# A change to a kernel

A Trainium2 kernel in Tile for eight cores. Each change is traced through the code before it is run; then its result is given, and at the end why.

## The inputs

From the reference program:

~~~python
D_MODEL = 2048
BATCH = 1
SEQ = 256
DEPTH = 1
GRID_W = 64
CTX_LEN = 256
EPS = 1e-6
POOL_GROUPS = 4
POOL_WINDOWS = (2, 4, 8, 16)
POOL_W = D_MODEL // 2
POOL_GC = POOL_W // POOL_GROUPS
POOL_OUT = D_MODEL // POOL_GROUPS
FOUR_GROUPS = 4
FOUR_W = D_MODEL // 2
FOUR_GC = FOUR_W // FOUR_GROUPS
D_SSD = D_MODEL
HEAD_DIM = 64
SSD_HEADS = D_SSD // HEAD_DIM
SSD_GROUPS = 4
HEADS_PER_GROUP = SSD_HEADS // SSD_GROUPS
D_STATE = 128
CONV_W = 5
CHUNK = 128
D_FF = ((8 * D_MODEL // 3 + 255) // 256) * 256
XBC = D_SSD + 2 * SSD_GROUPS * D_STATE
SSD_IN = XBC + 2 * SSD_HEADS
Z_OFF = SSD_IN
POOL_OFF = Z_OFF + D_SSD
FOUR_OFF = POOL_OFF + POOL_W
GATE_OFF = FOUR_OFF + FOUR_W
N_IN = GATE_OFF + 3 * D_MODEL
kernel_name = "hybrid_pool_fourier_ssd_prefix_dit"
_drawn_inputs = setup_float32
def setup_float32(seed: int = 0) -> dict:
    key = jax.random.key(0)
    ks = jax.random.split(key, 26)
    f32 = jnp.float32
    nrm = lambda k, shape, s: jax.random.normal(k, shape, f32) * s
    dt0 = jnp.exp(jax.random.uniform(ks[12], (DEPTH, 2, SSD_HEADS), f32, math.log(1e-3), math.log(1e-1)))
    return {
        "x": nrm(ks[0], (BATCH, SEQ, D_MODEL), 1.0),
        "c": nrm(ks[1], (BATCH, D_MODEL), 1.0),
        "ctx": nrm(ks[2], (BATCH, CTX_LEN, D_MODEL), 1.0),
        "c_ctx": nrm(ks[3], (D_MODEL,), 1.0),
        "w_ada": nrm(ks[4], (DEPTH, D_MODEL, 6 * D_MODEL), 0.5 * D_MODEL ** -0.5),
        "b_ada": nrm(ks[5], (DEPTH, 6 * D_MODEL), 0.01),
        "norm_mix_w": 1.0 + nrm(ks[6], (DEPTH, D_MODEL), 0.05),
        "norm_ffn_w": 1.0 + nrm(ks[7], (DEPTH, D_MODEL), 0.05),
        "w_in": nrm(ks[8], (DEPTH, D_MODEL, N_IN), D_MODEL ** -0.5),
        "conv_w": nrm(ks[9], (DEPTH, CONV_W, XBC), CONV_W ** -0.5),
        "conv_b": nrm(ks[10], (DEPTH, XBC), 0.01),
        "a_log": jnp.log(jax.random.uniform(ks[11], (DEPTH, 2, SSD_HEADS), f32, 1.0, 16.0)),
        "dt_bias": dt0 + jnp.log(-jnp.expm1(-dt0)),
        "d_skip": 1.0 + nrm(ks[13], (DEPTH, SSD_HEADS), 0.1),
        "ssd_norm_w": 1.0 + nrm(ks[14], (DEPTH, D_SSD), 0.05),
        "w_ssd_out": nrm(ks[15], (DEPTH, D_SSD, D_MODEL), D_SSD ** -0.5),
        "w_pool": nrm(ks[16], (DEPTH, POOL_GROUPS, POOL_GC, POOL_OUT), POOL_GC ** -0.5),
        "pool_scale": 1.0 + nrm(ks[17], (DEPTH, D_MODEL), 0.05),
        "w_fourier": nrm(ks[18], (DEPTH, FOUR_W, D_MODEL), FOUR_W ** -0.5),
        "w_out": nrm(ks[19], (DEPTH, D_MODEL, D_MODEL), D_MODEL ** -0.5),
        "w_ffn_gate": nrm(ks[20], (DEPTH, D_MODEL, D_FF), D_MODEL ** -0.5),
        "w_ffn_up": nrm(ks[21], (DEPTH, D_MODEL, D_FF), D_MODEL ** -0.5),
        "w_ffn_down": nrm(ks[22], (DEPTH, D_FF, D_MODEL), D_FF ** -0.5),
        "final_norm_w": 1.0 + nrm(ks[23], (D_MODEL,), 0.05),
    }
def setup_float32(seed=0):
    import zlib
    import numpy as np
    out = dict(_drawn_inputs(seed))
    spreads = {}
    factors = {'ctx': 5.477,
     'c_ctx': 5.234,
     'b_ada': 4.558,
     'norm_mix_w': 3.438,
     'norm_ffn_w': 3.723,
     'conv_b': 59.61,
     'd_skip': 200.0,
     'ssd_norm_w': 23.834,
     'pool_scale': 6.794}
    for name, (base, spread) in spreads.items():
        noise = np.random.default_rng([zlib.crc32(name.encode()), seed]).standard_normal(out[name].shape)
        drawn = base * np.exp(spread * noise) if base else spread * noise
        out[name] = __import__('jax').numpy.asarray(drawn.astype(out[name].dtype))
    for name, factor in factors.items():
        out[name] = (out[name] * factor).astype(out[name].dtype)
    return out
def setup_inputs():
    return {k: jnp.asarray(v).astype(jnp.bfloat16) for k, v in setup_float32(0).items()}
~~~

## The kernel

This version passes the check below. Parts that the changes do not touch are left out, as marked.

~~~python
import numpy as np
import ml_dtypes
from concourse import mybir
import concourse.bass as bass
BF = mybir.dt.bfloat16
F32 = mybir.dt.float32
ACT = mybir.ActivationFunctionType
ALU = mybir.AluOpType
ET = mybir.EngineType
RG = [list(range(8))]
EPS = 1e-6
CORE = ("core_a", "core_b", "hbm")
def input_shard_spec():
    return {
        "w_ssd_out": (None, None, CORE),
        "w_fourier": (None, None, CORE),
        "w_out": (None, None, CORE),
        "w_ffn_gate": (None, None, CORE),
        "w_ffn_up": (None, None, CORE),
        "w_ffn_down": (None, CORE, None),
    }
def _box(n, w):
    i = np.arange(n)
    lo = np.clip(i - w // 2, 0, n)
    hi = np.clip(i + (w - w // 2), 0, n)
    m = np.zeros((n, n))
    for r in range(n):
        m[r, lo[r]:hi[r]] = 1.0 / (hi[r] - lo[r])
    return m
def _constants():
    b16 = ml_dtypes.bfloat16
    t = np.arange(128)
    U = (t[:, None] <= t[None, :]).astype(np.float32)
    L = (t[:, None] >= t[None, :]).astype(np.float32)
    tri = np.concatenate([U, np.ones((128, 128), np.float32), L], axis=1).astype(b16)
    a = 2 * np.pi * np.outer(np.arange(256), np.arange(256)) / 256
    C, S = np.cos(a) / 16, np.sin(a) / 16
# ... lines 38 to 48 left out
    selc = np.zeros((128, 8), np.float32)
# ... lines 50 to 52 left out
    return tri, np.eye(128).astype(b16), kc, cc, selc.astype(b16)
def bc(ap, axis, shape):
    return ap.unsqueeze(axis).to_broadcast(shape)
def kernel(tc, ins, outs):
    nc = tc.nc
    PE, V, A, G = nc.tensor, nc.vector, nc.scalar, nc.gpsimd
# ... lines 59 to 63 left out
    grpG = nc.gpsimd.partition_id() // 2
# ... lines 65 to 68 left out
    def after(later, earlier, why):
        tc.add_manual_dep(later.ins, earlier.ins.name, mybir.DependencyInfo(mybir.DependencyClass.Sync, mybir.DependencyReason.DATA), reason=why)
# ... lines 71 to 84 left out
    with tc.tile_pool(name="big", bufs=1) as big, tc.tile_pool(name="sm", bufs=1) as sm, \
            tc.tile_pool(name="ps", bufs=8, space=bass.MemoryType.PSUM) as pp, \
            tc.manual_schedule(engines={ET.PE, ET.SP, ET.DVE, ET.Activation, ET.Pool}):
        def B(name, shape, off, dt=BF):
            return big.tile(shape, dt, name=name, offset=off)
        def T(name, shape, dt=BF, tag=None):
            return sm.tile(shape, dt, name=name, tag=tag or name)
        def PS(name, shape, dt=F32):
            return pp.tile(shape, dt, name=name, tag="bank")
        def mm(o, l, r, start=False, stop=False):
            return PE.matmul(o, l, r, start=start, stop=stop, skip_group_check=True)
# ... lines 96 to 124 left out
        nc.scalar.dma_start(out=rowsA[:], in_=bada[:, bass.ds(pidA * 256, 256)])
        nc.scalar.dma_start(out=rowsN[:], in_=ins["norm_mix_w"][0][bass.ds(pidA * 256, 256)].rearrange("(j p) -> j p", p=128))
        small = []
        def ld(out, in_):
            small.append((out, in_))
        def rowld(r0, vec, off, n):
            ld(rows[r0:r0 + n, :], vec[bass.ds(off, n * 128)].rearrange("(j p) -> j p", p=128))
        brow = T("brow", [1, 288])
        V.memset(brow[0:1, 16:32], 0.0)
        for ct in range(3):
            off = pid * 256 + ct * 128 if ct < 2 else (pid % 2) * 512 + grp * 128 + 2048
            ld(rows[16 + 5 * ct:21 + 5 * ct, :], ins["conv_w"][0][:, bass.ds(off, 128)])
            if ct != 1:
                rowld(36 + ct, ins["conv_b"][0], off, 2 if ct == 0 else 1)
        for i, n in enumerate(("dt_bias", "a_log")):
            ld(brow[0:1, 8 * i:8 * i + 8], ins[n][0][:, bass.ds(pid * 4, 4)].unsqueeze(0))
        ld(brow[0:1, 16:20], ins["d_skip"][0][bass.ds(pid * 4, 4)].unsqueeze(0))
        ld(brow[0:1, 32:288], ins["final_norm_w"][bass.ds(pid * 256, 256)].unsqueeze(0))
        rows2 = T("rows2", [6, 128])
        ld(rows2[0:2, :], ins["ssd_norm_w"][0][bass.ds(pid * 256, 256)].rearrange("(j p) -> j p", p=128))
        ld(rows2[4:6, :], ins["norm_ffn_w"][0][bass.ds(pid * 256, 256)].rearrange("(j p) -> j p", p=128))
        ld(rows2[2:4, :], ins["pool_scale"][0][bass.ds(pid * 256, 256)].rearrange("(j p) -> j p", p=128))
        selc = T("selc", [128, 8])
        ld(selc[:], selc_c[:])
        tri = T("tri", [128, 384])
        ld(tri[:], tri_c[:])
        kc = T("kc", [128, 2, 512], tag="cs4")
        cc_ = T("cc", [128, 2, 256], tag="cc")
        def load2(o, i, n=2):
            load(o, i)
            for _ in range(n):
                if small:
                    a, b = small.pop(0)
                    nc.sync.dma_start(out=a, in_=b)
        kp = lambda ap: ap.rearrange("(k p) n -> p k n", p=128)
        pk = lambda ap: ap.rearrange("(p k) n -> p k n", p=128)
        win = kp(ins["w_in"][0])
        wada = pk(ins["w_ada"][0])
        for tt in range(2):
            load(own[32 * tt:32 * tt + 32, :], ins["x" if tt == 0 else "ctx"][0][bass.ds(pid * 32, 32), :])
        for ch in (1, 0):
            for h in range(2):
                load2(ada1[:, 8 * h:8 * h + 8, ch * 256:(ch + 1) * 256], wada[:, 8 * h:8 * h + 8, bass.ds(ch * 2048 + pid * 256, 256)], 2 * (ch == 0))
        load2(w1[:, 0:8, 0:256], win[:, 0:8, bass.ds(pid * 256, 256)], 4)
        ones_r = T("ones_r", [1, 128])
        V.memset(ones_r[:], 1.0)
# ... lines 171 to 175 left out
        G.memset(e8[:], float(np.e))
        class Exchange:
            def __init__(self, *dsts):
                self.cm = tc.collective(replica_groups=RG, shared_outs=list(dsts), sems=len(dsts))
                self.cc = self.cm.__enter__()
                self.n = 0
                self.open = []
            def send(self, dst, src, pattern="R p f -> S p R f", how="repeat"):
                sem = self.cc.sems[self.n]
                self.n += 1
                self.open.append((sem, self.cc.remote_dma_broadcast_einops(dst, src, remote_sem=sem, **{how: pattern}), dst))
            def wait(self, n=1):
                for _ in range(n):
                    sem, inc, dst = self.open.pop(0)
                    self.cc.wait_inc(sem, inc, acquire=[dst])
            def close(self):
                self.cm.__exit__(None, None, None)
        def hilo(dst, src):
            V.tensor_copy(dst[:, 0:2], src)
            return V.tensor_tensor(dst[:, 2:4], src, dst[:, 0:2], ALU.subtract)
        adag = T("adag", [128, 8, 8], F32)
        xa = Exchange(xg[0][:], adag[:], xg[1][:], cg[:])
        cs = T("cs", [128, 16, 2])
        ss = T("ss", [64, 2], F32)
# ... lines 200 to 208 left out
        for h in range(2):
            V.tensor_scalar(own[:, h * 1024:(h + 1) * 1024], own[:, h * 1024:(h + 1) * 1024], rst[:], float(np.sqrt(2048.0)), ALU.mult, ALU.mult)
            for k in range(8 * h, 8 * h + 8):
                PE.transpose(tp[:, k, :], own[:, k * 128:(k + 1) * 128], ident[0:64, 0:64])
            A.copy(xs_[h][:].rearrange("p (k t) -> p k t", k=8), tp[:, 8 * h:8 * h + 8, 0:32])
        V.tensor_copy(cs_[:].rearrange("p (k t) -> p k t", k=16), tp[:, :, 32:64])
        xa.send(xg[0][:], xs_[0][:])
        colpA = PS("colpA", [128, 14], BF)
        for j in range(2):
# ... lines 218 to 220 left out
        V.tensor_copy(colsA[:], colpA[:])
        bada_col = lambda ch: colsA[:, 0:12].rearrange("p (j c) -> p c j", c=6)[:, ch, :]
        adav = T("adav", [128, 2, 4], F32)
        sc_t = T("sc_t", [128, 2, 2], F32)
        for ch in (1, 0):
            ap1 = PS("ap1", [128, 2, 2])
            for j in range(2):
                for k in range(16):
                    mm(ap1[:, j, :], ada1[:, k, ch * 256 + j * 128:ch * 256 + (j + 1) * 128], cs[:, k, :], start=(j == 0 and k == 0), stop=(k == 15))
            for j in range(2):
                if ch == 1:
                    V.tensor_scalar(sc_t[:, j, :], ap1[:, j, :], bada_col(1)[:, j:j + 1], 1.0, ALU.add, ALU.add)
                    V.tensor_scalar(adav[:, j, 0::2], sc_t[:, j, :], colsA[:, 12 + j:13 + j], None, ALU.mult)
                else:
                    adone = V.tensor_scalar(adav[:, j, 1::2], ap1[:, j, :], bada_col(0)[:, j:j + 1], None, ALU.add)
        xa.send(adag[:], adav[:].rearrange("p j v -> p (j v)"))
        xa.send(xg[1][:], xs_[1][:])
        adat = lambda k, v: adag[:, k // 2, 4 * (k % 2) + v:4 * (k % 2) + v + 1]
        held[:] = [adone]
        load2(w1[:, 8:16, 0:256], win[:, 8:16, bass.ds(pid * 256, 256)], 4)
        load2(w1[:, :, 256:384], win[:, :, bass.ds((pid % 2) * 512 + grp * 128 + 2048, 128)], 9)
        wdt = B("wdt", [128, 16, 2, 32], 130048)
        load2(wdt[:].rearrange("p k d q -> p k (d q)")[:, :, 0:36], win[:, :, bass.ds(pid * 4 + 3072, 36)], 8)
        for _ in range(len(small)):
            a_, b_ = small.pop(0)
            nc.sync.dma_start(out=a_, in_=b_)
        for h in range(2):
            load(wz[:, 8 * h:8 * h + 8, :], win[:, 8 * h:8 * h + 8, bass.ds(pid * 256 + 3136, 256)])
        load(kc[:], kc_c[bass.ds(pid, 1)].rearrange("o p a b -> p (o a) b"))
        load(cc_[:], cc_c[bass.ds(pid, 1)].rearrange("o p a b -> p (o a) b"))
        for h in range(2):
            load(wpf[:, 8 * h:8 * h + 8, :], win[:, 8 * h:8 * h + 8, bass.ds(grp * 256 - (pid % 2) * 1024 + 6208, 256)])
        hT = B("hT", [128, 16, 512], 140288)
        def modulate(c0, v, src, ks, plan):
            for k in ks:
                o, a, b = hT[:, k, c0:c0 + 256].rearrange("p (r t) -> p r t", r=8), adat(k, v), adat(k, v + 1)
                e = plan[k % len(plan)]
                if e == "A":
                    A.activation(o, src(k), ACT.Identity, scale=a, bias=b)
                else:
                    {"V": V, "G": G}[e].tensor_scalar(o, src(k), a, b, ALU.mult, ALU.add)
        xsrc = lambda k: xg[k // 8][:, :, (k % 8) * 32:(k % 8) * 32 + 32]
        csrc = lambda k: cg[:, :, k * 32:k * 32 + 32]
        xa.wait(2)
        modulate(0, 0, xsrc, range(8), "VAVG")
        xa.send(cg[:], cs_[:])
        xa.wait(1)
        modulate(0, 0, xsrc, range(8, 16), "VAVG")
        xa.wait(1)
        xa.close()
        uT = T("uT", [128, 3, 260])
        uTc = T("uTc", [128, 3, 260])
        for u in (uT, uTc):
            G.memset(u[:, :, 0:2], 0.0)
            G.memset(u[:, :, 258:260], 0.0)
        def proj(uo, c0, cts, copy=A.copy):
            n = len(cts)
            p_ = PS("pj", [128, 2, 256])
            for k in range(16):
                for i, ct in enumerate(cts):
                    mm(p_[:, i, :], w1[:, k, ct * 128:(ct + 1) * 128], hT[:, k, c0:c0 + 256], start=(i == 0 and k == 0), stop=(k == 15))
            copy(uo[:, cts[0]:cts[0] + n, 2:258], p_[:, 0:n, :])
        dtp = PS("dtp", [128, 4, 8])
        def dtproj(tts):
            for tt in tts:
                for k in range(16):
                    mm(dtp[:, tt, :], hT[:, k, tt * 128:(tt + 1) * 128], wdt[:, k, :, 0:4], start=(tt == 0 and k == 0), stop=(k == 15))
        colp = PS("colp", [128, 48], BF)
        PE.transpose(colp[:], rows[:], ident[0:48, 0:48])
        cols = T("cols", [128, 48], F32)
        V.tensor_copy(cols[:], colp[:])
        def conv(e, u, ct, i, acc, tmp=None):
            w = lambda tap: cols[:, 16 + 5 * ct + tap:17 + 5 * ct + tap]
            def step(tap):
                src = u[:, i, tap:tap + 256]
                if tap == 0:
                    e.tensor_scalar(acc[:], src, w(0), 0.0, ALU.mult, ALU.add)
                elif tmp is None:
                    e.scalar_tensor_tensor(acc[:], src, w(tap), acc[:], ALU.mult, ALU.add)
                else:
                    e.tensor_scalar(tmp[:], src, w(tap), 0.0, ALU.mult, ALU.add)
                    e.tensor_tensor(acc[:], acc[:], tmp[:], ALU.add)
            return [lambda tap=tap: step(tap) for tap in range(5)]
        def run(*chains):
            for steps in zip(*chains):
                for f in steps:
                    f()
        def silu_col(dst, acc, ct):
            A.activation(dst, acc[:], ACT.Silu, bias=cols[:, 36 + ct:37 + ct])
        def to_rows(dst, src, n):
            p_ = PS("trp", [128, 2, 128 * n], BF)
            for tt in range(2):
                for i in range(n):
                    PE.transpose(p_[:, tt, i * 128:(i + 1) * 128], src[:, i, tt * 128:(tt + 1) * 128], ident[:])
            A.copy(dst[:], p_[:])
        proj(uT, 0, [0, 1])
        bcp = PS("bcp", [128, 288])
        mm(bcp[:], ones_r[:], brow[:], start=True, stop=True)
        brd = T("brd", [128, 288], F32)
        V.tensor_copy(brd[:, 0:20], bcp[:, 0:20])
        modulate(256, 2, csrc, range(16), "VAVG")
        A.activation(brd[:, 32:288], bcp[:, 32:288], ACT.Copy, scale=float(np.sqrt(2048.0)))
        nega = T("nega", [128, 8], F32)
        G.tensor_tensor(nega[:], e8[:], brd[:, 8:16], ALU.pow)
        accx = [B("accx%d" % i, [128, 256], 119808 + 1024 * i, F32) for i in range(2)]
        xsT = B("xsT", [128, 2, 256], 125952)
        run(conv(V, uT, 0, 0, accx[0]), conv(V, uT, 1, 1, accx[1]))
        for i in range(2):
            silu_col(xsT[:, i, :], accx[i], i)
        xs = T("xs", [128, 2, 256], tag="xs")
        xc = T("xc", [128, 2, 256], tag="xc")
        xcT = B("xcT", [128, 2, 256], 132096)
        proj(uTc, 256, [0, 1])
        for i in range(2):
            silu_col(xsT[:, i, :], accx[i], i)
        dtproj((0, 1, 2, 3))
        dtv = T("dtv", [128, 4, 8], F32)
        tmp8 = T("tmp8", [128, 4, 8], F32)
        V.tensor_tensor(dtv[:], dtp[:], bc(brd[:, 0:8], 1, [128, 4, 8]), ALU.add)
        V.scalar_tensor_tensor(tmp8[:], dtv[:], -1.0, dtv[:], ALU.mult, ALU.min)
        A.activation(tmp8[:], tmp8[:], ACT.Exp)
        A.activation(tmp8[:], tmp8[:], ACT.Ln, bias=1.0)
        sel = B("sel", [128, 8, 128], 123904)
        G.tensor_copy(sel[:], bc(selc[:], 2, [128, 8, 128]))
        da2 = [T("da2_%d" % i, [128, 2, 128]) for i in range(2)]
        for t_ in da2:
            G.memset(t_[:], 0.0)
        accc = [B("accc%d" % i, [128, 256], 115712 + 1024 * i, F32) for i in range(2)]
        tmpc = [B("tmpc%d" % i, [128, 256], 117760 + 1024 * i, F32) for i in range(2)]
        proj(uT, 0, [2], V.tensor_copy)
        accB = T("accB", [128, 256], F32)
        accC = T("accC", [128, 256], F32)
        run(conv(V, uT, 2, 2, accB))
        proj(uTc, 256, [2])
        wgs = []
        ada2 = []
        def load_wg(i):
            wgs.append(B("wg%d" % i, [128, 16, 256], 57344 + 8192 * i))
            for h in range(2):
                load(wgs[i][:, 8 * h:8 * h + 8, :], win[:, 8 * h:8 * h + 8, bass.ds(pid * 256 + 7232 + 2048 * i, 256)])
        def load_ada2(i, hold=()):
            t_ = B("ada2_%d" % i, [128, 16, 256], adaS[i])
            ada2.append(t_)
            for h in range(2):
                if h == 1:
                    held.extend(hold)
                load(t_[:, 8 * h:8 * h + 8, :], wada[:, 8 * h:8 * h + 8, bass.ds((3, 4, 2, 5)[i] * 2048 + pid * 256, 256)])
        load_wg(0)
        load_wg(1)
        load_ada2(0)
        load_ada2(1)
        load_wg(2)
        load(wpool[:], ins["w_pool"][0][bass.ds(grp, 1), :, bass.ds((pid % 2) * 256, 256)].rearrange("o (c p) e -> p (o c) e", p=128))
        load(wfour[:, 4:8, :], kp(ins["w_fourier"][0])[:, 4:8, :])
        for h in range(2):
            load(wssd[:, 8 * h:8 * h + 8, :], kp(ins["w_ssd_out"][0])[:, 8 * h:8 * h + 8, :])
        to_rows(xs, xsT, 2)
        V.scalar_tensor_tensor(dtv[:], dtv[:], 0.0, tmp8[:], ALU.max, ALU.add)
        dall = T("dall", [128, 4, 8], F32)
        V.scalar_tensor_tensor(dall[:], dtv[:], -1.0, bc(nega[:], 1, [128, 4, 8]), ALU.mult, ALU.mult)
        for tt in range(2):
            d4 = [t_[:, tt, :].rearrange("p (d h q) -> p d h q", d=2, h=2)[:, :, :, 0:4] for t_ in da2]
            src = bc(dall[:, tt, :].rearrange("p (d q) -> p d q", d=2), 2, [128, 2, 2, 4])
            V.tensor_copy(d4[0], src)
            V.tensor_tensor(d4[1], src, d4[0], ALU.subtract)
        dac = T("dac", [128, 2, 2, 2, 4])
        dsrc = dall[:, 2:4, :].rearrange("p t (d q) -> p t d q", d=2)
        V.tensor_copy(dac[:, :, :, 0, :], dsrc)
        V.tensor_tensor(dac[:, :, :, 1, :], dsrc, dac[:, :, :, 0, :], ALU.subtract)
        own_B = T("own_B", [128, 256])
        own_Bc = T("own_Bc", [128, 256])
        silu_col(own_B[:], accB, 2)
        cX = [f for p in zip(conv(G, uTc, 0, 0, accc[0], tmpc[0]), conv(G, uTc, 1, 1, accc[1], tmpc[1])) for f in p]
        run(cX[:8])
        Bg = B("Bg", [128, 8, 256], 12288)
        Bcg = B("Bcg", [128, 8, 256], 119808)
        xbc = Exchange(Bg[:], Bcg[:])
        xbc.send(Bg[:], own_B[:])
        run(cX[8:])
        zp = PS("zp", [128, 2, 256])
        def zproj(j):
            for k in range(16):
                mm(zp[:, j, :], wz[:, k, j * 128:(j + 1) * 128], hT[:, k, 0:256], start=(j == 0 and k == 0), stop=(k == 15))
        zproj(0)
        rp = PS("rp", [128, 256])
        for i in range(2):
            mm(rp[0:64, :], da2[i][:, 0, 0:64], tri[:, 0:256], start=(i == 0))
            mm(rp[0:64, 128:256], da2[i][:, 1, 0:64], tri[:, 0:128], stop=(i == 1))
        for i in range(2):
            mm(rp[64:128, :], da2[i][:, 1, 64:128], tri[:, 128:384], start=(i == 0))
            mm(rp[64:128, 0:128], da2[i][:, 0, 64:128], tri[:, 256:384], stop=(i == 1))
        R = T("R", [128, 256])
        A.copy(R[:], rp[:])
        cd = PS("cd", [128, 2, 2, 2, 4])
        onesf = tri[:, 128:256]
        c8 = lambda t_, tt, d: t_[:, tt, d].rearrange("p i q -> p (i q)")
        mm(c8(cd, 0, 0), tri[:, 256:384], c8(dac, 0, 0), start=True)
        mm(c8(cd, 0, 0), onesf, c8(dac, 1, 0), stop=True)
        mm(c8(cd, 1, 0), tri[:, 256:384], c8(dac, 1, 0), stop=True)
        mm(c8(cd, 0, 1), tri[:, 0:128], c8(dac, 0, 1), stop=True)
        mm(c8(cd, 1, 1), onesf, c8(dac, 0, 1))
        mm(c8(cd, 1, 1), tri[:, 0:128], c8(dac, 1, 1), stop=True)
        cB = conv(V, uTc, 2, 2, accC)
        run(cB[:3])
        V.tensor_tensor(R[32:64, :], rp[32:64, :], R[32:64, :], ALU.subtract)
        V.tensor_tensor(R[96:128, :], rp[96:128, :], R[96:128, :], ALU.subtract)
        wdec = T("wdec", [128, 2, 8], F32)
        wd4 = wdec[:].rearrange("p t (d q) -> p t d q", d=2)
        V.tensor_tensor(wd4, cd[:, :, :, 0, :], dsrc, ALU.subtract)
        V.tensor_tensor(wd4, cd[:, :, :, 1, :], wd4, ALU.add)
        run(cB[3:])
        bcT = T("bcT", [128, 1, 256])
        silu_col(bcT[:, 0, :], accC, 2)
        for i in range(2):
            silu_col(xcT[:, i, :], accc[i], i)
        zproj(1)
        to_rows(own_Bc[:].rearrange("p (t c) -> p t c", t=2), bcT, 1)
        xbc.send(Bcg[:], own_Bc[:])
        q4 = lambda t_, st: t_[:, st, :].rearrange("p (h q) -> p h q", q=64)
        xd = [B("xd%d" % d, [128, 2, 256], 134144 + 1024 * d) for d in range(2)]
        xw = [B("xw%d" % d, [128, 2, 256], 136192 + 1024 * d) for d in range(2)]
        xk = B("xk", [128, 2, 256], 138240)
        for st in range(2):
            G.tensor_tensor(q4(xk, st), q4(xs, st), bc(brd[:, 16:20], 2, [128, 4, 64]), ALU.mult)
            for d in range(2):
                G.tensor_tensor(q4(xd[d], st), q4(xs, st), bc(dtv[:, st, 4 * d:4 * d + 4], 2, [128, 4, 64]), ALU.mult)
        to_rows(xc, xcT, 2)
        A.activation(wdec[:], wdec[:], ACT.Exp)
        V.tensor_tensor(wdec[:], wdec[:], dtv[:, 2:4, :], ALU.mult)
        BC = T("BC", [128, 2, 256])
        xbc.wait(1)
        G.tensor_copy(BC[:], Bg[:, bass.ds(grpG * 2, 2), :])
        for dd in range(2):
            for st in range(2):
                G.tensor_tensor(q4(xw[dd], st), q4(xc, st), bc(wdec[:, st, 4 * dd:4 * dd + 4], 2, [128, 4, 64]), ALU.mult)
        Bc = T("Bc", [128, 2, 128])
        xbc.wait(1)
        G.tensor_copy(Bc[:].rearrange("p t c -> p (t c)"), Bcg[:, bass.ds(grpG * 2, 1), :].rearrange("p o f -> p (o f)"))
        xbc.close()
        tz = T("tz", [128, 2, 256])
        A.activation(tz[:], zp[:], ACT.Tanh, scale=0.5)
        sz = T("sz", [128, 2, 256], tag="sz")
        V.scalar_tensor_tensor(sz[:], tz[:], 1.0, zp[:], ALU.add, ALU.mult)
        asp = PS("asp", [128, 2, 8])
        for st in range(2):
            mm(asp[:, st, :], R[:, st * 128:(st + 1) * 128], selc[:], start=(st == 0), stop=True)
        nA = T("nA", [128, 2, 8], F32)
        V.tensor_scalar(nA[:], asp[:], -1.0, None, ALU.mult)
        eA = B("eA", [128, 8, 256], 95232)
        Ef0 = B("Ef0", [128, 4, 256], 125952)
        Ef1 = B("Ef1", [128, 4, 128], 128000)
        Eb0 = T("Eb0", [128, 4, 128])
        Eb1 = B("Eb1", [128, 4, 256], 130048)
        df0 = B("df0", [128, 4, 256], 107520, F32)
        df1 = B("df1", [128, 4, 128], 111616, F32)
        db0 = B("db0", [128, 4, 128], 113664, F32)
        db1 = B("db1", [128, 4, 256], 115712, F32)
        CBf0 = T("CBf0", [128, 256])
        CBf1 = T("CBf1", [128, 128])
        CBb0 = T("CBb0", [128, 128])
        CBb1 = T("CBb1", [128, 256])
        uf = B("uf", [128, 2, 256], 129024)
        pf = None
        def pfproj(tt):
            for k in range(16):
                mm(pf[:, tt, :], hT[:, k, tt * 128:(tt + 1) * 128], wpf[:, k, :], start=(tt == 0 and k == 0), stop=(k == 15))
        for d in range(2):
            for hh in range(2):
                bp = PS("bp", [128, 2, 256])
                for i in range(2):
                    hd = 4 * d + 2 * hh + i
                    mm(bp[:, i, :], sel[:, hd, :], R[:], start=(i == 0), stop=True)
                for i in range(2):
                    h = 2 * hh + i
                    hd = 4 * d + h
                    if d == 0:
                        V.tensor_scalar(df0[:, h, :], bp[:, i, :], nA[:, 0, hd:hd + 1], 0.0, ALU.add, ALU.min)
                        V.tensor_scalar(df1[:, h, :], bp[:, i, 128:256], nA[:, 1, hd:hd + 1], 0.0, ALU.add, ALU.min)
                    else:
                        V.tensor_scalar(db0[:, h, :], bp[:, i, 0:128], nA[:, 0, hd:hd + 1], 0.0, ALU.add, ALU.min)
                        V.tensor_scalar(db1[:, h, :], bp[:, i, :], nA[:, 1, hd:hd + 1], 0.0, ALU.add, ALU.min)
                A.activation(eA[:, 4 * d + 2 * hh:4 * d + 2 * hh + 2, :], bp[:], ACT.Exp)
            if d == 0:
                pf = PS("pf", [128, 2, 256])
                pfproj(0)
            for E_, D_ in (((Ef0, df0), (Ef1, df1)), ((Eb0, db0), (Eb1, db1)))[d]:
                A.activation(E_[:], D_[:], ACT.Exp)
        pfproj(1)
        A.copy(uf[:], pf[:])
        cbp = PS("cbp", [128, 2, 256])
        for st in range(2):
            mm(cbp[:, st, :], BC[:, 0, st * 128:(st + 1) * 128], BC[:, 1, :], start=(st == 0), stop=True)
        V.tensor_tensor(CBf0[:], cbp[:, 0, :], tri[:, 0:256], ALU.mult)
        V.tensor_tensor(CBf1[:], cbp[:, 1, 128:256], tri[:, 0:128], ALU.mult)
        V.tensor_tensor(CBb0[:], cbp[:, 0, 0:128], tri[:, 256:384], ALU.mult)
        V.tensor_tensor(CBb1[:], cbp[:, 1, :], tri[:, 128:384], ALU.mult)
        for E_, CB, n in ((Ef0, CBf0, 256), (Ef1, CBf1, 128), (Eb0, CBb0, 128), (Eb1, CBb1, 256)):
            V.tensor_tensor(E_[:], E_[:], bc(CB[:], 1, [128, 4, n]), ALU.mult)
        V.tensor_tensor(eA[:], eA[:], bc(BC[:, 1, :], 1, [128, 8, 256]), ALU.mult)
        Y0 = B("Y0", [128, 8, 260], 107520)
        Y1 = B("Y1", [128, 8, 256], 107520 + 4160)
        Fg = B("Fg", [128, 8, 2, 256], 115840)
        fl = lambda t_: t_[:].rearrange("p r c t -> p r (c t)")
        xb = Exchange(Y1[:], Y0[:], fl(Fg))
        th = T("th", [128, 3, 2, 256])
        def gates(i, between=None):
            p_ = PS("gt", [128, 2, 256])
            for j in range(2):
                for k in range(16):
                    if between and j == 1 and k == 5:
                        between()
                    mm(p_[:, j, :], wgs[i][:, k, j * 128:(j + 1) * 128], hT[:, k, 0:256], start=(j == 0 and k == 0), stop=(k == 15))
            A.activation(th[:, i], p_[:], ACT.Tanh, scale=0.5)
        av = T("av", [128, 4, 2], F32)
        def ada_part(i):
            p2 = PS("ap2", [128, 2])
            for j in range(2):
                for k in range(16):
                    mm(p2[:, j:j + 1], ada2[i][:, k, j * 128:(j + 1) * 128], cs[:, k, 0:1], start=(j == 0 and k == 0), stop=(k == 15))
            V.tensor_tensor(av[:, i, :], p2[:], bada_col((3, 4, 2, 5)[i]), ALU.add)
        colp2 = PS("colp2", [128, 6], BF)
        PE.transpose(colp2[:], rows2[:], ident[0:6, 0:6])
        cols2 = T("cols2", [128, 6], F32)
        V.tensor_copy(cols2[:], colp2[:])
        gates(0)
        hs = PS("hs", [128, 2, 256])
        for d in range(2):
            for st in range(2):
                mm(hs[:, d, :], Bc[:, st, :], xw[d][:, st, :], start=(d == 0 and st == 0), stop=(st == 1))
        hst = T("hst", [128, 2, 256])
        A.copy(hst[:], hs[:])
        gf = B("gf", [128, 2, 512], 132096)
        for ct in range(2):
            p_ = PS("gp", [128, 512])
            for tt in range(2):
                mm(p_[:], uf[:, tt, ct * 128:(ct + 1) * 128], kc[:, tt, :], start=(tt == 0), stop=(tt == 1))
            A.copy(gf[:, ct, 0:256], p_[:, 0:256])
            A.activation(gf[:, ct, 256:512], p_[:, 256:512], ACT.Copy, scale=-1.0)
        yp = PS("yp", [128, 2, 256])
        first = True
        for pr in range(2):
            for st in range(2):
                mm(yp[:, pr, st * 128:(st + 1) * 128], xk[:, st, pr * 128:(pr + 1) * 128], ident[:], start=first)
                first = False
        for pr in range(2):
            for i in range(2):
                h = 2 * pr + i
                o = yp[64 * i:64 * i + 64, pr, :]
                hc = slice(h * 64, h * 64 + 64)
                mm(o, xd[0][:, 0, hc], Ef0[:, h, :])
                mm(o[:, 128:256], xd[0][:, 1, hc], Ef1[:, h, :])
                mm(o[:, 0:128], xd[1][:, 0, hc], Eb0[:, h, :])
                mm(o, xd[1][:, 1, hc], Eb1[:, h, :])
                mm(o, hst[:, 0, hc], eA[:, h, :])
                mm(o, hst[:, 1, hc], eA[:, 4 + h, :], stop=True)
        yz = T("yz", [128, 2, 256])
        V.tensor_tensor(yz[:], yp[:], sz[:], ALU.mult)
# ... lines 578 to 584 left out
        for o in range(2):
            for ct in range(2):
                for i in range(2):
                    mm(fp[:, o, :], (cc_, kc)[i][:, ct, (256 + o * 128 if i else o * 128):(384 + o * 128 if i else 128 + o * 128)], gf[:, ct, i * 256:(i + 1) * 256], start=(o == 0 and ct == 0 and i == 0), stop=(ct == 1 and i == 1))
        f0 = T("f0", [128, 2, 256])
        A.copy(f0[:], fp[:])
        ada_part(1)
        Af = T("Af", [128, 2], F32)
        V.scalar_tensor_tensor(Af[:], av[:, 1, :], 1.0, cols2[:, 4:6], ALU.add, ALU.mult)
        ssp = PS("ssp", [128, 2])
        for tt in range(2):
            for j in range(2):
                mm(ssp[:, tt:tt + 1], sq[:, j, tt * 128:(tt + 1) * 128], ones_c[:], start=(tt == 0 and j == 0), stop=(j == 1))
        ydone = hilo(y0[:, 256:260], ssp[:])
        xb.send(Y1[:], y1[:])
        xb.send(Y0[:], y0[:])
        xb.send(fl(Fg), f0[:].rearrange("p c t -> p (c t)"))
        load_ada2(2, [ydone])
        for h in range(2):
            load(wout[:, 8 * h:8 * h + 8, :], kp(ins["w_out"][0])[:, 8 * h:8 * h + 8, :])
        xown = T("xown", [128, 2, 256])
        load(xown[:], ins["x"][0].rearrange("(a p) d -> p a d", p=128)[:, :, bass.ds(pid * 256, 256)])
        xb.wait(2)
        gates(1)
        ssg = T("ssg", [128, 4, 2], F32)
# ... lines 610 to 612 left out
        dg8 = T("dg8", [128, 8, 128])
        V.tensor_tensor(dg8[:], bc(ident[:], 1, [128, 8, 128]), bc(ssg[:].rearrange("p g t -> p (g t)"), 2, [128, 8, 128]), ALU.mult)
        rb = T("rb", [128, 4, 256], tag="cs4")
        yn = B("yn", [128, 8, 2, 256], 132096)
        def scale_y():
            for i in range(2):
                p_ = PS("rbp", [128, 2, 256])
                mm(p_[:].rearrange("p a b -> p (a b)"), ones_m[:], dg8[:, 4 * i:4 * i + 4, :].rearrange("p a b -> p (a b)"), start=True, stop=True)
                A.copy(rb[:, 2 * i:2 * i + 2, :], p_[:])
            for t in range(2):
                ts = slice(t * 128, (t + 1) * 128)
                for g in range(4):
                    w = bc(rb[:, g, ts], 1, [128, 2, 128])
                    V.tensor_tensor(yn[:, 2 * g:2 * g + 2, 0, ts], Y0[:, 2 * g:2 * g + 2, ts], w, ALU.mult)
                    V.tensor_tensor(yn[:, 2 * g:2 * g + 2, 1, ts], Y1[:, 2 * g:2 * g + 2, ts], w, ALU.mult)
        gates(2, scale_y)
        xb.wait(1)
        xb.close()
        gus = [B("gu%d" % q, [128, 4, 1408], 11264 * q) for q in range(4)]
        wgt, wup = kp(ins["w_ffn_gate"][0]), kp(ins["w_ffn_up"][0])
        def load_gu2(q, h, a):
            load(gus[q][:, 2 * a:2 * a + 2, 704 * h:704 * h + 704], (wgt, wup)[h][:, 4 * q + 2 * a:4 * q + 2 * a + 2, :])
        def load_gu(q, h):
            load(gus[q][:, :, 704 * h:704 * h + 704], (wgt, wup)[h][:, 4 * q:4 * q + 4, :])
        load_gu(0, 0)
        def gu(k, m):
            w = gus[k // 4][:, k % 4, :]
            if m == 5:
                return gu5[:, k, :]
            return w[:, m * 128:(m + 1) * 128] if m < 5 else w[:, 704 + (m - 6) * 128:704 + (m - 5) * 128]
        C_ = [B("C%d" % t, [128, 8, 256], 140480 + 4096 * t) for t in range(2)]
        D_ = [B("D0", [128, 8, 256], 124032), B("D1", [128, 8, 258], 148672)]
        Ds = T("Ds", [128, 8, 4])
        xcd = Exchange(C_[0][:], C_[1][:], D_[0][:], D_[1][:], Ds[:])
        m32s = T("m32s", [128, 2, 128], F32, tag="cc")
        ypl = T("ypl_s", [128, 2, 128], F32)
# ... lines 649 to 651 left out
        for t in range(2):
            ppl = PS("ypl", [128, 2, 128])
            for j in range(2):
                for ct in range(2):
                    mm(ppl[:, j, :], wpool[:, ct, j * 128:(j + 1) * 128], Fg[:, bass.ds(grpP * 2 + 1, 1), ct, tsl[t]].rearrange("p o t -> p (o t)"), start=(j == 0 and ct == 0), stop=(ct == 1))
            pfo = PS("yfo", [128, 2, 128])
            for j in range(2):
                for r in range(8):
                    mm(pfo[:, j, :], wfour[:, r, j * 128:(j + 1) * 128], Fg[:, 2 * (r // 2), r % 2, tsl[t]], start=(j == 0 and r == 0), stop=(r == 7))
            for j in range(2):
                A.activation(ypl[:, j, :], ppl[:, j, :], ACT.Copy, scale=cols2[:, 2 + j:3 + j])
# ... lines 663 to 666 left out
            for j in range(2):
                for k in range(16):
                    mm(ysp[:, j, :], wssd[:, k, j * 128:(j + 1) * 128], yn[:, k // 2, k % 2, tsl[t]], start=(j == 0 and k == 0), stop=(k == 15))
            V.scalar_tensor_tensor(m32s[:], th[:, 2, :, tsl[t]], 1.0, ysp[:], ALU.add, ALU.mult)
            mbdone = V.tensor_tensor(mb[t][:], m32s[:], ypl[:], ALU.add)
            xcd.send(C_[t][:], mb[t][:].rearrange("p j t -> p (j t)"))
            if t == 0:
                held[:] = [mbdone]
                load_gu2(0, 1, 0)
                load_gu2(0, 1, 1)
            else:
                held[:] = [mbdone]
                load_gu2(1, 0, 0)
        xcd.wait(2)
        ada_part(2)
        gm = T("gm", [128, 2], F32)
        V.tensor_scalar(gm[:], av[:, 2, :], 0.5, None, ALU.mult)
        gmA = T("gmA", [128, 2], F32)
        V.tensor_tensor(gmA[:], gm[:], Af[:], ALU.mult)
# ... lines 686 to 689 left out
        xT = T("xT", [128, 2, 256])
        A.copy(xT[:], xTp[:])
        gu5 = B("gu5", [128, 16, 128], 95232)
        def pack5(q, a=0, n=4):
            V.tensor_copy(gu5[:, 4 * q + a:4 * q + a + n, :].rearrange("p k (a c) -> p k a c", a=2), gus[q][:, a:a + n].rearrange("p k (a c) -> p k a c", a=2)[:, :, :, 640:704])
        xTA = B("xTA", [128, 2, 256], 153600, F32)
        for j in range(2):
            V.tensor_scalar(xTA[:, j, :], xT[:, j, :], Af[:, j:j + 1], None, ALU.mult)
        pack5(0)
        olp = [PS("olp%d" % t, [128, 2, 128]) for t in range(2)]
        xn32 = T("xn32", [128, 2, 256], F32, tag="dg")
        xhi = T("xhi", [128, 2, 256], tag="xc")
        xlo = T("xlo", [128, 2, 256], tag="xs")
        sq2 = T("sq2", [128, 2, 256], tag="sz")
        s_ = [T("s0", [128, 256]), T("s1", [128, 258])]
        ssq = T("ssq", [128, 4])
        scol = lambda t, j: slice(j * (128 + t), j * (128 + t) + 128)
        for t in range(2):
            for j2 in range(2):
# ... lines 709 to 728 left out
        xcd.send(D_[1][:], s_[1][:])
        xcd.wait(1)
        wdn = B("wdn", [128, 6, 2048], 45056)
        G.memset(wdn[64:128, 5, :], 0.0)
# ... lines 733 to 737 left out
        NB = (4, 3)
        slot = [{m: (i // n, i % n) for i, m in enumerate(order)} for n in NB]
        acc = [[PS("acc%d%d" % (t, i), [128, NB[t], 128 + t]) for i in range(3 + t)] for t in range(2)]
        def ffn(t, q, k0=0, n=4):
            w = 128 + t
            for m in order:
                a_, b_ = slot[t][m]
                for k in range(4 * q + k0, 4 * q + k0 + n):
                    mm(acc[t][a_][:, b_, :], gu(k, m), D_[t][:, k // 2, (k % 2) * w:(k % 2) * w + w], start=(b_ == 0 and k == 0), stop=(k == 15))
# ... lines 747 to 755 left out
        G.tensor_tensor(xlo[:], xn32[:], xhi[:], ALU.subtract)
        xcd.wait(2)
        xcd.close()
        ffn(0, 1, 0, 2)
# ... lines 760 to 808 left out
        def down(jj, s2, t, p_, nj):
            for i in range(2):
                for j in range(nj):
                    et = 2 * (2 * s2 + i) + (j if nj == 2 else jj)
                    for q in (5, 0, 1, 2, 3, 4):
                        mm(p_[:, i, j, :], wdn[:, q, et * 128:(et + 1) * 128], hid[:, q, tsx[t]], start=(i == 0 and j == 0 and q == 5), stop=(q == 4))
        def evac(n, part, p_, s2):
            (V.tensor_copy if n % 2 == 0 else A.copy)(part[:, 2 * s2:2 * s2 + 2], p_[:])
# ... lines 817 to 828 left out
        def residual(t, xf, j):
            mm(xf[j][:], xhi[:, j, tsx[t]], ident[:], start=True)
            mm(xf[j][:], xlo[:, j, tsx[t]], ident[:])
        def add_partials(t, xf, j):
            for r in range(8):
                mm(xf[j][:], E0[:, r, j, :] if t == 0 else E1[j][:, r, 0, :], dgf[:, j, :], stop=(r == 7))
        fo = [[T("fo%d%d" % (t, j), [128, 128 + 2 * j]) for j in range(2)] if t else T("fo0", [128, 258]) for t in range(2)]
        ss4 = T("ss4", [128, 2, 2], F32)
        def rows(t, xf, j):
            A.activation(sq2[:, j, tsx[t]], xf[j][:], ACT.Square, accum_out=ss4[:, t, j:j + 1])
            o = fo[1][j] if t else fo[0]
            c = 0 if t else 128 * j
            V.tensor_tensor(o[:, c:c + 128], xf[j][:], brd[:, 32 + 128 * j:160 + 128 * j], ALU.mult)
            if j == 0:
                V.tensor_scalar(ss4[:, t, 0:1], ss4[:, t, 0:1], 256 * EPS, None, ALU.add)
            else:
                c += 128
                V.tensor_tensor(o[:, c:c + 1], ss4[:, t, 0:1], ss4[:, t, 1:2], ALU.add)
                return V.scalar_tensor_tensor(o[:, c + 1:c + 2], ss4[:, t, 0:1], ss4[:, t, 1:2], o[:, c:c + 1], ALU.add, ALU.subtract)
        def rstd(t, S):
            rf = T("rf%d" % t, [128, 1], F32)
            V.tensor_reduce(rf[:], S, axis=mybir.AxisListType.XY, op=ALU.add)
            G.tensor_tensor(rf[:], rf[:], neghalf[:, 0:1], ALU.pow)
            return rf
        def finish(t, F_, rf):
            o_ = B("o%d" % t, [128, 8, 2, 128], 117888 + 4096 * t)
            def store(a, n):
                return nc.sync.dma_start(out=out[0, tsx[t], a * 256:(a + n) * 256], in_=o_[:, a:a + n].rearrange("p a j c -> p (a j c)"))
# ... lines 857 to 868 left out
        for jj in range(2):
# ... lines 870 to 874 left out
            if jj == 0:
# ... lines 876 to 880 left out
                for j in range(2):
                    residual(0, xf0, j)
                xe.wait(1)
                for j in range(2):
                    add_partials(0, xf0, j)
                    rows(0, xf0, j)
                xe.send(F0[:], fo[0][:])
        xe.wait(2)
        rf0 = rstd(0, F0[:, :, 256:258])
        xf1 = [PS("xf", [128, 128]) for _ in range(2)]
# ... lines 891 to 895 left out
        store0 = finish(0, F0, rf0)
        xe.wait(1)
        add_partials(1, xf1, 1)
        fdone = rows(1, xf1, 1)
        xe.send(F1[1][:], fo[1][1][:])
        after(store0(), fdone, "exchange first")
        xe.wait(2)
        finish(1, F1, rstd(1, F1[1][:, :, 128:130]))
        xe.close()
~~~

## The check

Each version is built for the chip and then run in the instruction-level simulator with its race detector on. The run must end, and the outputs must be finite and agree with the reference within bounds. A version can fail by a data race, a semaphore race, a deadlock, NaN or inf, wrong values, a read of memory that it has not written, or a refusal by the build. The simulator fills memory that was never written with NaN and refuses most reads of bytes that still belong to an earlier tile. Tile gives a tile its slot at its first write; tiles of one tag take their slots in the order in which the code first writes them, while other ready work may be reordered; a deadlock over slots is found when the kernel is built.

## Change 1, to the kernel above

~~~diff
--- before.py
+++ after.py
@@ -325,8 +325,6 @@
         accx = [B("accx%d" % i, [128, 256], 119808 + 1024 * i, F32) for i in range(2)]
         xsT = B("xsT", [128, 2, 256], 125952)
         run(conv(V, uT, 0, 0, accx[0]), conv(V, uT, 1, 1, accx[1]))
-        for i in range(2):
-            silu_col(xsT[:, i, :], accx[i], i)
         xs = T("xs", [128, 2, 256], tag="xs")
         xc = T("xc", [128, 2, 256], tag="xc")
         xcT = B("xcT", [128, 2, 256], 132096)
@@ -347,6 +345,9 @@
             G.memset(t_[:], 0.0)
         accc = [B("accc%d" % i, [128, 256], 115712 + 1024 * i, F32) for i in range(2)]
         tmpc = [B("tmpc%d" % i, [128, 256], 117760 + 1024 * i, F32) for i in range(2)]
+        Bg = B("Bg", [128, 8, 256], 12288)
+        Bcg = B("Bcg", [128, 8, 256], 49152)
+        xbc = Exchange(Bg[:], Bcg[:])
         proj(uT, 0, [2], V.tensor_copy)
         accB = T("accB", [128, 256], F32)
         accC = T("accC", [128, 256], F32)
@@ -392,9 +393,6 @@
         silu_col(own_B[:], accB, 2)
         cX = [f for p in zip(conv(G, uTc, 0, 0, accc[0], tmpc[0]), conv(G, uTc, 1, 1, accc[1], tmpc[1])) for f in p]
         run(cX[:8])
-        Bg = B("Bg", [128, 8, 256], 12288)
-        Bcg = B("Bcg", [128, 8, 256], 119808)
-        xbc = Exchange(Bg[:], Bcg[:])
         xbc.send(Bg[:], own_B[:])
         run(cX[8:])
         zp = PS("zp", [128, 2, 256])
@@ -402,7 +400,8 @@
             for k in range(16):
                 mm(zp[:, j, :], wz[:, k, j * 128:(j + 1) * 128], hT[:, k, 0:256], start=(j == 0 and k == 0), stop=(k == 15))
         zproj(0)
-        rp = PS("rp", [128, 256])
+        rc = PS("rc", [128, 304])
+        rp = rc[:, 0:256]
         for i in range(2):
             mm(rp[0:64, :], da2[i][:, 0, 0:64], tri[:, 0:256], start=(i == 0))
             mm(rp[0:64, 128:256], da2[i][:, 1, 0:64], tri[:, 0:128], stop=(i == 1))
@@ -410,11 +409,11 @@
             mm(rp[64:128, :], da2[i][:, 1, 64:128], tri[:, 128:384], start=(i == 0))
             mm(rp[64:128, 0:128], da2[i][:, 0, 64:128], tri[:, 256:384], stop=(i == 1))
         R = T("R", [128, 256])
-        A.copy(R[:], rp[:])
-        cd = PS("cd", [128, 2, 2, 2, 4])
+        A.copy(R[:], rp)
+        cd = rc[:, 256:288].rearrange("p (t d i q) -> p t d i q", t=2, d=2, i=2)
         onesf = tri[:, 128:256]
         c8 = lambda t_, tt, d: t_[:, tt, d].rearrange("p i q -> p (i q)")
-        mm(c8(cd, 0, 0), tri[:, 256:384], c8(dac, 0, 0), start=True)
+        mm(c8(cd, 0, 0), tri[:, 256:384], c8(dac, 0, 0))
         mm(c8(cd, 0, 0), onesf, c8(dac, 1, 0), stop=True)
         mm(c8(cd, 1, 0), tri[:, 256:384], c8(dac, 1, 0), stop=True)
         mm(c8(cd, 0, 1), tri[:, 0:128], c8(dac, 0, 1), stop=True)
@@ -434,38 +433,16 @@
         for i in range(2):
             silu_col(xcT[:, i, :], accc[i], i)
         zproj(1)
-        to_rows(own_Bc[:].rearrange("p (t c) -> p t c", t=2), bcT, 1)
-        xbc.send(Bcg[:], own_Bc[:])
-        q4 = lambda t_, st: t_[:, st, :].rearrange("p (h q) -> p h q", q=64)
-        xd = [B("xd%d" % d, [128, 2, 256], 134144 + 1024 * d) for d in range(2)]
-        xw = [B("xw%d" % d, [128, 2, 256], 136192 + 1024 * d) for d in range(2)]
-        xk = B("xk", [128, 2, 256], 138240)
-        for st in range(2):
-            G.tensor_tensor(q4(xk, st), q4(xs, st), bc(brd[:, 16:20], 2, [128, 4, 64]), ALU.mult)
-            for d in range(2):
-                G.tensor_tensor(q4(xd[d], st), q4(xs, st), bc(dtv[:, st, 4 * d:4 * d + 4], 2, [128, 4, 64]), ALU.mult)
-        to_rows(xc, xcT, 2)
         A.activation(wdec[:], wdec[:], ACT.Exp)
-        V.tensor_tensor(wdec[:], wdec[:], dtv[:, 2:4, :], ALU.mult)
-        BC = T("BC", [128, 2, 256])
-        xbc.wait(1)
-        G.tensor_copy(BC[:], Bg[:, bass.ds(grpG * 2, 2), :])
-        for dd in range(2):
-            for st in range(2):
-                G.tensor_tensor(q4(xw[dd], st), q4(xc, st), bc(wdec[:, st, 4 * dd:4 * dd + 4], 2, [128, 4, 64]), ALU.mult)
-        Bc = T("Bc", [128, 2, 128])
-        xbc.wait(1)
-        G.tensor_copy(Bc[:].rearrange("p t c -> p (t c)"), Bcg[:, bass.ds(grpG * 2, 1), :].rearrange("p o f -> p (o f)"))
-        xbc.close()
         tz = T("tz", [128, 2, 256])
         A.activation(tz[:], zp[:], ACT.Tanh, scale=0.5)
         sz = T("sz", [128, 2, 256], tag="sz")
         V.scalar_tensor_tensor(sz[:], tz[:], 1.0, zp[:], ALU.add, ALU.mult)
-        asp = PS("asp", [128, 2, 8])
+        asp = rc[:, 288:304].rearrange("p (t h) -> p t h", t=2)
         for st in range(2):
-            mm(asp[:, st, :], R[:, st * 128:(st + 1) * 128], selc[:], start=(st == 0), stop=True)
+            mm(asp[:, st, :], R[:, st * 128:(st + 1) * 128], selc[:], stop=True)
         nA = T("nA", [128, 2, 8], F32)
-        V.tensor_scalar(nA[:], asp[:], -1.0, None, ALU.mult)
+        V.tensor_scalar(nA[:], asp, -1.0, None, ALU.mult)
         eA = B("eA", [128, 8, 256], 95232)
         Ef0 = B("Ef0", [128, 4, 256], 125952)
         Ef1 = B("Ef1", [128, 4, 128], 128000)
@@ -486,6 +463,8 @@
                 mm(pf[:, tt, :], hT[:, k, tt * 128:(tt + 1) * 128], wpf[:, k, :], start=(tt == 0 and k == 0), stop=(k == 15))
         for d in range(2):
             for hh in range(2):
+                if d == 1 and hh == 1:
+                    pfproj(1)
                 bp = PS("bp", [128, 2, 256])
                 for i in range(2):
                     hd = 4 * d + 2 * hh + i
@@ -503,9 +482,30 @@
             if d == 0:
                 pf = PS("pf", [128, 2, 256])
                 pfproj(0)
+                to_rows(own_Bc[:].rearrange("p (t c) -> p t c", t=2), bcT, 1)
+                to_rows(xc, xcT, 2)
+                V.tensor_tensor(wdec[:], wdec[:], dtv[:, 2:4, :], ALU.mult)
+                q4 = lambda t_, st: t_[:, st, :].rearrange("p (h q) -> p h q", q=64)
+                xd = [B("xd%d" % d, [128, 2, 256], 134144 + 1024 * d) for d in range(2)]
+                xw = [B("xw%d" % d, [128, 2, 256], 136192 + 1024 * d) for d in range(2)]
+                xk = B("xk", [128, 2, 256], 138240)
+                for st in range(2):
+                    G.tensor_tensor(q4(xk, st), q4(xs, st), bc(brd[:, 16:20], 2, [128, 4, 64]), ALU.mult)
+                    for d in range(2):
+                        G.tensor_tensor(q4(xd[d], st), q4(xs, st), bc(dtv[:, st, 4 * d:4 * d + 4], 2, [128, 4, 64]), ALU.mult)
+                xbc.send(Bcg[:], own_Bc[:])
+                BC = T("BC", [128, 2, 256])
+                xbc.wait(1)
+                G.tensor_copy(BC[:], Bg[:, bass.ds(grpG * 2, 2), :])
+                for dd in range(2):
+                    for st in range(2):
+                        G.tensor_tensor(q4(xw[dd], st), q4(xc, st), bc(wdec[:, st, 4 * dd:4 * dd + 4], 2, [128, 4, 64]), ALU.mult)
+                Bc = T("Bc", [128, 2, 128])
+                xbc.wait(1)
+                G.tensor_copy(Bc[:].rearrange("p t c -> p (t c)"), Bcg[:, bass.ds(grpG * 2, 1), :].rearrange("p o f -> p (o f)"))
+                xbc.close()
             for E_, D_ in (((Ef0, df0), (Ef1, df1)), ((Eb0, db0), (Eb1, db1)))[d]:
                 A.activation(E_[:], D_[:], ACT.Exp)
-        pfproj(1)
         A.copy(uf[:], pf[:])
         cbp = PS("cbp", [128, 2, 256])
         for st in range(2):
~~~

### Trace

1. The hunks, in order.
 - Hunk 1 drops the first of two `silu_col(xsT[:, i, :], accx[i], i)` loops.
 - Hunk 2 opens `xbc` earlier, before `proj(uT, 0, [2], ...)`. `Bg` stays at 12288 and `Bcg` moves from 119808 to 49152.
 - Hunk 3 removes the old opening.
 - Hunks 4 and 5 put `rp` and `cd` into one PSUM tile `rc` [128, 304]: columns 0:256 and 256:288. The first `cd` matmul loses `start=True`.
 - Hunk 6 places `asp` in `rc` 288:304 without start, and takes out the block from `to_rows(own_Bc...)` to `xbc.close()`. The Exp of `wdec` stays.
 - Hunk 7 issues `pfproj(1)` before the last `bp`.
 - Hunk 8 reinserts the block inside `if d == 0`, after `pfproj(0)`, and drops the old `pfproj(1)`.

2. Hunk 1: is `xsT` still written before it is read? The context keeps a loop after `proj(uTc, 256, [0, 1])` with the same destination, source and column. `accx` comes from `run(conv(V, uT, 0, ...), ...)` and is not rewritten between. The reader `to_rows(xs, xsT, 2)` follows that loop, so the removed loop was a duplicate.

3. Hunk 2, bytes. Each landing buffer is 8*256*2 = 4096 bytes: `Bg` is 12288..16384, `Bcg` 49152..53248. Printed neighbours: `wg0` starts at 57344; `wdn` (45056..69632) and `gus[1]` (11264..22528) are created well after `xbc.close()`. `accx`, `sel` and `xsT` lie above 115000. Offsets of `w1`, `wz`, `wpf`, `cg`, `xg`, `ada1` and `adaS` are in left-out lines.

4. Could the earlier opening claim bytes that are still needed? `proj(uT, 0, [2])` and `proj(uTc, 256, [2])` read `w1` after the opening. `w1` must cover 16*384*2 = 12288 bytes; if it starts at 0 it ends exactly where `Bg` begins, but its offset is not printed. For 49152, `cg` is a tile of 8192 bytes whose last reads, `modulate(256, 2, csrc, ...)`, stand before the new opening, whereas `wz` and `wpf` are read afterwards. The printed lines cannot show which tile occupies those bytes; no printed tile collides, and this remains the residual risk.

5. Exchange order. `xa.close()` precedes the opening of `xbc`, and `xbc.close()` precedes the opening of `xb`, so no two exchanges are open together. `sems=len(dsts)` gives two semaphores. `send(Bg)` takes `sems[0]`, `send(Bcg)` takes `sems[1]`; the waits pop them in that order. Each has one send and one wait, with no sharing.

6. Can the cores wait on each other in a circle? `Bg` is sent from `own_B`, which needs `accB` and ACT. `Bcg` is sent from `own_Bc`, which needs `bcT`, PE transposes and an ACT copy. In the moved block the Pool work ahead of it is the `xk` and `xd` products, fed by `xs`, `brd` and `dtv`. Neither send needs data received in `xbc`, and both are written ahead of the wait that needs them. Every core therefore sends before it waits.

7. Accumulation bits in `rc`: 304*4 = 1216 bytes, one 2048-byte bank. For i=0, `mm(rp[0:64, :], ..., start=True)` clears the bank in quadrants 0 and 1, then sets columns 0:256. `rp[0:64, 128:256]` adds, and i=1 adds both pieces. The second loop starts on 64:128, which clears only quadrants 2 and 3. The Trainium skill's PSUM page limits a clear to the bank and the quadrants written, so the upper start leaves the lower sums alone.

8. Does `cd` without start add onto stale data? After step 7, columns 256:304 are clear in all four quadrants. `c8(cd, 0, 0)` at 256:264 overwrites, and the `onesf` product adds. `cd(1,0)` at 272:280 overwrites. `cd(0,1)` at 264:272 overwrites. `cd(1,1)` at 280:288 overwrites, then adds. `asp` st=0 at 288:296 and st=1 at 296:304 overwrite. No start follows in this tile, so nothing is cleared under an open sum.

9. Bank collisions: ACT reads `rp` while PE may write `cd`; Vector reads `rp` and `cd` before PE writes `asp`. All are views of one tile `rc`, and Tile orders accesses by different engines to one bank of one tensor. The cost is serialisation: `cd` after `A.copy(R[:], rp)`, `asp` after the `wd4` reads. The waits run PE→ACT→PE→Vector→PE, each on earlier-written work, so there is no cycle.

10. Operands. The 5-D view of `cd` splits 32 contiguous columns as 2*2*2*4; `cd[:, :, :, 0, :]` is [128,2,2,4], matching `dsrc`. Each Vector instruction takes one PSUM input: `cd` with `dsrc`, `cd` with `wd4`, `rp` with `R`, or `asp` alone. `R[32:64]` pairs quadrant 1 with quadrant 1. Moved Pool instructions touch only SBUF.

11. PSUM slots. Near the loop the tiles run `zp`, `rc`, `bp`, `bp`, `pf`, `trp`, `trp`, `bp`, `bp`, `cbp`. Eight slots serve them. `zp` ends at `sz` and `rc` at `nA`, both issued before the first `bp`; only `pf` stays open across the loop. The ninth and tenth tiles reuse banks whose readers precede them in every queue.

12. `pf`: d=0 runs `pfproj(0)` with start at k=0; d=1, hh=1 runs `pfproj(1)` on the other 256 columns without start, whose bits are clear. It runs once, before `A.copy(uf[:], pf[:])`. Intervening `bp` and `trp` starts are in other banks.

13. Moved names. `xcT` (132096..133120) is written by `silu_col` and read by the moved `to_rows(xc, xcT, 2)`; its region is next claimed by `gf`, after the loop. `Eb1` at 130048..132096, `Ef0` at 125952 and `uf` at 129024 stay clear of `xcT`, `xd`, `xw` and `xk`. `db1` (115712..119808) covers `accc` and `tmpc`, whose reads precede it and which Tile tracks.

14. Is anything read before the reinserted block makes it? `BC` is first read in `cbp`, `Bc` and `xw` in `hs`, `xd` and `xk` in `yp`: all after the loop. `wdec` gets its Exp before the loop, its `dtv` product in d=0, then its read in `xw`. That product needs only `wdec` and `dtv`, so its new place among the Vector queue's `df` work adds no backward wait.

15. Weighing: the riskiest access is `cd` and `asp` entering the bank of `rp` with no start; the two starts of `rp`, covering all quadrants, close it for values, and same-bank ordering within one tile closes it for collisions. The one open point is the hidden owner of 49152..53248 and of 12288..16384 at the earlier opening; a live owner there could surface as a deadlock. No printed line shows one, so the forecast is a pass.

Verdict before the run: it passes the check (chance of passing: 77 in 100).

### Result

The version read memory that it had not written, or went out of bounds.

~~~text
concourse.bass_interp.WorkerFailure: Worker process crashed during simulation: 2 (exit code 1), 6 (exit code 1), 7 (exit code 1), 8 (exit code 1)
Worker 2 raised RuntimeError: Attempt to read data for sbuf tensor db0_715 (id: 95) accessed memory that's potentially conflicting with
- xg1_121 (line 89, id: 14)
(The other workers' errors are in this exception's `raised`, and on stderr.)
~~~

## Trying a fix

The message says worker 2 read db0_715 (id 95) on bytes still belonging to xg1_121 (line 89, id 14). `db0` starts at 113664 and holds 4*128*4 = 2048 bytes, first written by `V.tensor_scalar` when the outer `d` is 1. Hunk 8 put `for d in range(2):`, the loop over `xd`, inside the outer loop's `if d == 0`. It leaves `d` at 1, so the following `[d]` selects (Eb0, db0) and (Eb1, db1) in the first pass. `A.activation(Eb0, db0)` therefore precedes every write of `db0`, and `Ef0` and `Ef1` never get their Exp. The inner loop needs another name; `dd` mends every use at once. The comprehensions for `xd` and `xw` keep their own `d`, and the `xw` loop already uses `dd`.

~~~diff
--- before.py
+++ after.py
@@ -492,6 +492,6 @@
                 for st in range(2):
                     G.tensor_tensor(q4(xk, st), q4(xs, st), bc(brd[:, 16:20], 2, [128, 4, 64]), ALU.mult)
-                    for d in range(2):
-                        G.tensor_tensor(q4(xd[d], st), q4(xs, st), bc(dtv[:, st, 4 * d:4 * d + 4], 2, [128, 4, 64]), ALU.mult)
+                    for dd in range(2):
+                        G.tensor_tensor(q4(xd[dd], st), q4(xs, st), bc(dtv[:, st, 4 * dd:4 * dd + 4], 2, [128, 4, 64]), ALU.mult)
                 xbc.send(Bcg[:], own_Bc[:])
                 BC = T("BC", [128, 2, 256])
~~~

With `dd`, the outer `d` stays 0, so the first pass reads `df0` and `df1`, both written in that pass, and the second reads `db0` and `db1` after all four heads. Ranges, tile counts and PSUM order stay as they were; only dependencies of the four Exp instructions move. What the early stop may have hidden is a fault at the new `Bcg` place, 49152, in the values taken from `rc`, or in the later use of `pf`. The bit and slot counts favour a pass. Chance of passing: 86 in 100.

The patched version passed the check.

The run confirms the cure: with the outer `d` kept, each trip takes its own pair. It adds no order beyond what the pairs need and gives up nothing of the change; the printed code shows no other place to mend. No run tested the hunks singly, and the patched version was not run on a chip. The forecast's "only dependencies of the four Exp instructions move" is not right: only the first trip's two Exp instructions change operands, and the dependencies of the instructions that write or read `df0`, `df1`, `Ef0`, `Ef1` and `db0`, `db1` move with them.

## Why change 1 failed

The rule is Python's scoping: a `for` statement rebinds its name in the enclosing function, while a comprehension does not. In the kernel before the change the same inner loop stood ahead of the outer one, whose header then set `d` afresh.

A chip would be harmed too: with the slip, `Ef0` and `Ef1` stay unwritten by any Exp, yet `V.tensor_tensor(E_[:], E_[:], ...)` multiplies them and the `yp` matmuls use them (not run).

The trace in hindsight. Step 14 asked "Is anything read before the reinserted block makes it?" and followed only the block's tiles. No step asked which Python names the block rebinds. Step 12 spoke of the trips d=0 and d=1 without running the lines below the block, and step 13 checked that the moved names' regions stay clear without asking when `db0` is first written.

Two printed lines, the moved `for d in range(2):` and the `[d]` index after it, show the fault to a reader who runs trip d=0 by hand.

Step 15 ranked the shared `rc` bank and the earlier landing buffers as the main risks. Its "The one open point" was false, since the rebound `d` was open too, and its forecast of a pass fell with it. The patched version keeps both and passed, so neither caused this failure in the simulator. The trace named no second fault.

To carry over. When a block is moved into a Python loop that builds a kernel, check whether any statement in it, a `for` header or an assignment, rebinds a name that the lines after it still use, the enclosing loop's variable above all, and run those lines with the value it leaves.
